# A change to a kernel

A Trainium2 kernel in raw Bass. Each change is traced through the code before it is run; then its result is given, and at the end why.

## The inputs

From the reference program:

~~~python
D_MODEL = 1024
BATCH = 1
SEQ = 256
DEPTH = 2
N_MIXERS = 2
D_FF = 4 * D_MODEL
NORM_EPS = 1e-6
GLA_HEADS = 4
GLA_DK = D_MODEL // 2 // GLA_HEADS
GLA_DV = D_MODEL // GLA_HEADS
GLA_GATE_RANK = 16
GLA_TAU = 16.0
GLA_CHUNK = 64
GLA_IN = 2 * GLA_HEADS * GLA_DK + 2 * D_MODEL + GLA_GATE_RANK
DIFF_HEADS = 8
DIFF_DH = D_MODEL // DIFF_HEADS // 2
DIFF_DV = 2 * DIFF_DH
DIFF_IN = 3 * D_MODEL
ROPE_THETA = 500000.0
ROPE_DIM = DIFF_DH // 4
Q_BLOCK = 128
N_GLA = (DEPTH + 1) // 2
N_DIFF = DEPTH // 2
EPS = 1e-6
BLOCK = 128
RET_HEADS = D_MODEL // 256
RET_DK = 256
RET_DV = 2 * RET_DK
RET_QK = RET_HEADS * RET_DK
RET_V = RET_HEADS * RET_DV
RET_IN = 2 * RET_QK + 2 * RET_V
ROPE_BASE = 10000.0
SB_HEADS = D_MODEL // 64
SB_DH = 64
SB_IN = 3 * SB_HEADS * SB_DH
D_FF_2 = 2816
CONV_W = 3
_drawn_inputs = setup_inputs
def setup_inputs(seed=0):
    out = dict(first_inputs(seed))
    for name, value in second_inputs(seed + 1).items():
        if name != "x":
            out[name + "_2"] = value
    return out
def setup_inputs(seed=0):
    import zlib
    import numpy as np
    out = dict(_drawn_inputs(seed))
    spreads = {}
    factors = {'gla_b_a': 3.28,
     'gla_b_r': 8.0,
     'gla_norm_g': 3.488,
     'diff_subln_g': 3.161,
     'sb_norm_2': 5.107,
     'ffn_norm_2': 3.095,
     'ffn_conv_b_2': 3.135,
     'final_norm_2': 2.82}
    for name, (base, spread) in spreads.items():
        noise = np.random.default_rng([zlib.crc32(name.encode()), seed]).standard_normal(out[name].shape)
        drawn = base * np.exp(spread * noise) if base else spread * noise
        out[name] = __import__('jax').numpy.asarray(drawn.astype(out[name].dtype))
    for name, factor in factors.items():
        out[name] = (out[name] * factor).astype(out[name].dtype)
    return out
~~~

## The kernel

This version passes the check below. Parts that the changes do not touch are left out, as marked.

~~~python
import math
import numpy as np
import concourse.bass as bass
from concourse import mybir
from contextlib import ExitStack
P = 128
T = 256
TT = T // P
D = 1024
KT = D // P
DEPTH = 2
F_MLP = 4 * D
EPS = 1e-6
GH_, GDK, GDV, GCH = 4, 128, 256, 64
GRANK, GTAU = 16, 16.0
DH_, DDH, DDV = 8, 64, 128
ROPE_DIM, ROPE_THETA = 16, 500000.0
# ... lines 18 to 22 left out
NSLOT = 4
CHUNK = 2048
LAMBDA_INIT = 0.8 - 0.6 * math.exp(-0.3)
NEG = -2.0 ** 100
ROUND = 1.5 * 2.0 ** 23
# ... lines 28 to 34 stand in the diff
C_DQ = C_M0 + 2 * UNITS
C_DK, C_DV, C_DO = C_DQ + 4, C_DQ + 8, C_DQ + 12
C_M1 = C_DQ + 16
C_RQ = C_M1 + 2 * UNITS
C_RK, C_RV, C_RG, C_RO = C_RQ + 4, C_RQ + 8, C_RQ + 16, C_RQ + 24
C_F0 = C_RQ + 32
C_SQ = C_F0 + 3 * GROUPS
# ... lines 42 to 44 left out
SH_T, SC_T, SH_C, SC_C, GA_T, GA_C = range(6)
PART_OF = [0, 1, 3, 4, 2, 5]
ROW_GATES = (GA_T, 6 + GA_T, 6 + GA_C)
ADA_PARTS = 6 * DEPTH
ADA_STEPS = ADA_PARTS * KT
ADA_RING = 4
COL_C = 0
COL_ADAB = COL_C + KT
# ... lines 53 to 58 left out
NCOL = COL_CONV + 2 * 2 * FT * (CONV + 1)
# ... lines 60 to 62 left out
S_CAUS = S_SCAN + T
# ... lines 64 to 66 left out
S_INVF = S_NO + P
S_ONE = S_INVF + ROPE_DIM // 2
S_HALF = S_ONE + 1
NSHP = S_HALF + 8
# ... lines 71 to 78 left out
def build(nc, x_d, pos_d, stream_d, ada_d, cols_d, shp_d, retc_d, wa_d, wa2_d, br_d, gng_d, lam_d, sub_d,
# ... lines 80 to 85 left out
    with ctx:
# ... lines 87 to 97 left out
        acc = sb("acc", [P, D])
        ada_offset = nc.sbuf_base
        ada = sb("ada", [P, ADA_RING, D])
        cols = sb("cols", [P, NCOL])
        shp = sb("shp", [P, NSHP])
        mod = sb("mod", [P, ADA_PARTS * KT])
# ... lines 104 to 148 left out
        hid_hi = at("hid_hi", 7168, [2, 2, T], f32r)
        hid_lo = at("hid_lo", 8192, [2, 2, T], f32r)
# ... lines 151 to 185 left out
        ps = ctx.enter_context(nc.psum_tensor("ps", [P, 8, 512], f32))
# ... lines 187 to 193 left out
        ada_more = [sem(f"ada_more{i}") for i in range(ADA_RING)]
        ada_half = sem("ada_half")
        ada_step = sem("ada_step")
        ada_pe = sem("ada_pe")
        srow_done = sem("srow_done")
        ada_mm = sem("ada_mm")
        mod_done = sem("mod_done")
# ... lines 201 to 217 left out
        fc_tr = sem("fc_tr")
        hh_done = sem("hh_done")
        hl_done = sem("hl_done")
# ... lines 221 to 253 left out
        relu_done = sem("relu_done")
        sqh_done = sem("sqh_done")
        hid_done = sem("hid_done")
# ... lines 257 to 264 left out
        dtr_act = sem("dtr_act")
# ... lines 266 to 297 left out
        sq_done = sem("sq_done")
        rqk_done = sem("rqk_done")
        block = ctx.enter_context(nc.Block())
        (TR_N0, TR_GO, TR_N1, TR_N2, TR_DO, TR_N3, TR_N4, TR_RA, TR_RB, TR_N5, TR_N6, TR_N7) = range(12)
# ... lines 302 to 317 left out
        def split_of(stage, t, b):
            return HL_BASE[stage] + 4 * t + b + 1
# ... lines 320 to 323 left out
        def early_slot(s):
            r = s - ADA_RING
            if 0 <= r < 2 * NSLOT:
                return raw[:, r // 2, (r % 2) * D:(r % 2 + 1) * D], early_in[r], 16
            return ada[:, s % ADA_RING, :], ada_in[s % ADA_RING], 16 if s < ADA_RING else 32
        def slot_visit(c):
            return c if isinstance(c, tuple) else (c % NSLOT, c // NSLOT)
# ... lines 331 to 340 stand in the diff
            return (4, 6, 2)[p % 3]
        def bcast(ap, n):
# ... lines 343 to 345 left out
        def _(sp):
            sp.dma_start(cols[:, :], cols_d).then_inc(cols_in, 16)
            for s in range(2 * KT):
                part, k = s % 2, s // 2
                if s >= ADA_RING + 2 * NSLOT:
                    if part:
                        sp.wait_ge(ada_pe, (s - 2 * NSLOT - ADA_RING) // 2 + 1)
                    else:
                        sp.wait_ge(ada_step, s - 2 * NSLOT - ADA_RING + 2)
                if s == 2:
                    sp.dma_start(x[:, :, :], x_d).then_inc(x_in, 16)
                if s == 3:
                    sp.dma_start(shp[:, :], shp_d).then_inc(shp_in, 16)
                first = (part * KT + k) * P
                place, landed, _ = early_slot(s)
                sp.dma_start(place, ada_d[first:first + P, :]).then_inc(landed, 16)
            for c in range(NSLOT):
                sp.wait_ge(ada_step, ADA_RING + 2 * c + 2)
                sp.wait_ge(ada_pe, ADA_RING // 2 + c + 1)
                sp.dma_start(raw[:, c, :], stream_d[c * P:(c + 1) * P, :]).then_inc(raw_in[c], 16)
            with sp.Fori(1, NCHUNK // NSLOT) as i:
                for s in range(NSLOT):
                    sp.wait_ge(lo_done[s], i)
                    sp.dma_start(raw[:, s, :], stream_d[bass.ds((i * NSLOT + s) * P, P), :]).then_inc(raw_in[s], 16)
# ... lines 370 to 378 left out
        def _(pool):
# ... lines 380 to 394 left out
            def ada_load(s):
                pool.wait_ge(ada_step, s - ADA_RING + 1)
                pool.dma_start(ada[:, s % ADA_RING, :], ada_d[s * P:(s + 1) * P, :]).then_inc(ada_more[s % ADA_RING], 16)
# ... lines 398 to 402 left out
            pool.wait_ge(hl_done, 4)
            pool.memset(g_q[:, :, :, :, :], 0.0).then_inc(qzero, 1)
            for s in range(2 * KT + ADA_RING, 5 * KT):
                ada_load(s)
            pool.wait_ge(*y_read(Y_GR, 3))
            gate_bias(0)
            for h in range(GH_):
# ... lines 410 to 423 stand in the diff
                inverse_rms(stat[:, 1, 2 * h:2 * h + 2], stat[:, 0, 2 * h:2 * h + 2], 2, DDV).then_inc(drs, 1)
            for s in range(10 * KT + 6 + ADA_RING, 11 * KT + ADA_RING):
                ada_load(s)
            norm(3)
            gate_bias(2)
            for s in range(11 * KT + ADA_RING, ADA_STEPS):
                ada_load(s)
            pool.wait_ge(ada_step, ADA_STEPS)
            pool.dma_start(retc[:, :], retc_d).then_inc(retc_in, 16)
            pool.wait_ge(ada_mm, ADA_PARTS)
            pool.dma_start(acc[:, :], fg_d).then_inc(fg_in, 16)
            for t in range(TT):
                pool.wait_ge(mean_done, TT * 4 + t + 1)
                pool.tensor_tensor(rstd[:, 4 + 2 * t:6 + 2 * t], ssq[:, 10 + 2 * t:12 + 2 * t],
                                   shp[:, S_HALF:S_HALF + 2], ALU.pow).then_inc(rstd_done, 1)
            pool.dma_start(acc[:, :], fn_d).then_inc(fn_in, 16)
# ... lines 440 to 445 left out
        def _(act):
            ac = Count(act_chain)
            def hi(c):
                if not isinstance(c, tuple) and c >= NCHUNK:
                    return
                s, v = slot_visit(c)
                act.wait_ge(raw_in[s], v * 16 + 16)
                if isinstance(c, tuple) or v:
                    act.wait_ge(used[s], v)
                act.activation(w_hi[:, s, :], raw[:, s, :], ACT.Copy).then_inc(hi_done[s], 1)
            def square(x_count, n, dst=sq_out):
# ... lines 457 to 459 left out
                part = slice(half * 512, (half + 1) * 512)
                act.activation(dst[:, t, part], x[:, t, part], ACT.Square, scale=D ** -0.5,
                               accum_out=ssq[:, 2 * half + t:2 * half + t + 1]).then_inc(ssq_done, 1)
            def square_scaled(n):
                t, half = n // 2, n % 2
                act.wait_ge(xf_done, n + 1)
                part = slice(half * 512, (half + 1) * 512)
                act.activation(sq_fg[t][:, half, :], xn[:, t, part], ACT.Square, scale=D ** -0.5,
                               accum_out=ssq[:, 6 + 2 * half + t:7 + 2 * half + t]).then_inc(ssq_done, 1)
            def norm_tile(stage, t, scale_col, bias_col):
                for b in range(4):
                    if b % 2 == 0:
                        act.wait_ge(tr_done, 4 * stage + 2 * t + b // 2 + 1)
                    for kt in (2 * b, 2 * b + 1):
                        src = ps[:, 4 + 2 * t + kt // 4, (kt % 4) * P:(kt % 4 + 1) * P]
                        last = act.activation(h32[:, kt, t * P:(t + 1) * P], src, ACT.Identity,
                                              bias=bias_col(kt) if bias_col else 0.0, scale=scale_col(kt))
                    last.then_inc(hh_done, 1)
# ... lines 478 to 546 left out
            act.activation(maskr[:, P:4 * P], shp[:, S_CAUS:S_CAUS + 3 * P], ACT.Copy).then_inc(mask_done, 1)
# ... lines 548 to 558 left out
            act.activation(g_t[:, :, :], g_t[:, :, :], ACT.Ln, bias=shp[:, S_ONE:S_ONE + 1]).then_inc(ln_done, 1)
# ... lines 560 to 588 left out
            hi(C_M0)
            hi(C_M0 + 1)
            act.wait_ge(gsc_done, 2)
            boundary(1, X_GLA, TR_N1, lambda kt: gsc[:, KT + kt:KT + kt + 1],
# ... lines 593 to 626 stand in the diff
                     lambda kt: mod[:, (6 + SH_T) * KT + kt:(6 + SH_T) * KT + kt + 1], C_DQ)
            def d_features(dst, n):
                for b in range(4):
                    act.wait_ge(dtr, n + b + 1)
                    act.activation(dst[:, 2 * b:2 * b + 2, :].rearrange("p k t -> p (k t)"), ps[:, 4 + b, :],
                                   ACT.Copy).then_inc(dtr_act, 1)
            for c in range(C_DQ, C_DQ + 3):
# ... lines 634 to 780 left out
        def _(dve):
# ... lines 782 to 785 left out
            def lo(c):
                if not isinstance(c, tuple) and c >= NCHUNK:
                    return
                s, v = slot_visit(c)
                dve.wait_ge(hi_done[s], v + 1)
                dve.tensor_tensor(w_lo[:, s, :], raw[:, s, :], w_hi[:, s, :].bitcast(f32), ALU.subtract)\
                    .then_inc(lo_done[s], 1)
            def add_step(s, k, place, landed, fill, inc=1):
                dve.wait_ge(landed, fill)
                for half, done in ((slice(0, 512), ada_half), (slice(512, D), ada_step)):
                    rows, ck = place[:, half], csil[:, k:k + 1]
                    if k == 0:
                        dve.tensor_scalar(acc[:, half], rows, ck, None, ALU.mult).then_inc(done, inc)
                    else:
                        dve.wait_ge(done, s)
                        dve.scalar_tensor_tensor(acc[:, half], rows, ck, acc[:, half], ALU.mult, ALU.add)\
                            .then_inc(done, inc)
            def steps(first, n):
                for s in range(first, first + n):
                    if s % KT == 0:
                        dve.wait_ge(ada_mm, s // KT)
                    add_step(s, s % KT, ada[:, s % ADA_RING, :], ada_more[s % ADA_RING], 16 * ((s - 2 * KT) // ADA_RING + 1))
            def finish_part(p, bank):
                dve.wait_ge(ada_mm, p + 1)
                dve.tensor_tensor(mod[:, p * KT:(p + 1) * KT], ps[:, bank, 0:KT],
                                  cols[:, COL_ADAB + p * KT:COL_ADAB + (p + 1) * KT], ALU.add).then_inc(mod_done, 1)
# ... lines 812 to 827 left out
            def norm_split(stage):
                for b in range(4):
# ... lines 830 to 833 left out
                    dve.tensor_tensor(h_lo[:, pair, :], h32[:, pair, :], h_hi[:, pair, :].bitcast(f32), ALU.subtract)\
                        .then_inc(hl_done, 1)
            def split_tile(stage, t, first, n):
                for b in range(first, first + n):
                    part = slice(2 * b, 2 * b + 2), slice(t * P, (t + 1) * P)
                    dve.wait_ge(hh_done, split_of(stage, t, b))
                    link(dve.tensor_copy(h_hi[:, *part], h32[:, *part]))
                    dve.tensor_tensor(h_lo[:, *part], h32[:, *part], h_hi[:, *part].bitcast(f32), ALU.subtract)\
                        .then_inc(hl_done, 1)
            def split_stage(stage, dst, src_hi):
                for b in range(4):
                    dve.wait_ge(hh_done, HL_BASE[stage] + b + 1)
                    dve.tensor_tensor(dst[:, 2 * b:2 * b + 2, :].rearrange("p k t -> p (k t)"), ps[:, 4 + b, :],
                                      src_hi[:, 2 * b:2 * b + 2, :].rearrange("p k t -> p (k t)").bitcast(f32),
                                      ALU.subtract).then_inc(hl_done, 1)
            def make_diag(p):
                dve.wait_ge(mod_done, p + 1)
                for kt in range(KT):
                    last = dve.tensor_scalar(diag[:, kt, :], ident, mod[:, p * KT + kt:p * KT + kt + 1], None, ALU.mult)
                last.then_inc(diag_done, 1)
            def row_gate(n):
                dve.wait_ge(ada_mm, ROW_GATES[n] + 1)
                dve.wait_ge(gate_in, 16 * (n + 1))
                for j in range(2):
                    half = slice(j * 512, (j + 1) * 512)
                    last = dve.tensor_tensor(row[:, half], row[:, half], ps[:, 6 + j, :], ALU.subtract)
                last.then_inc(mod_done, 1)
# ... lines 861 to 867 left out
            def add_plain(y, b):
                dve.wait_ge(*y_written(y, b))
                half = slice((b % 2) * 512, (b % 2 + 1) * 512)
                dve.tensor_tensor(x[:, b // 2, half], x[:, b // 2, half], ps[:, b, :], ALU.add).then_inc(x_done, 1)
            def boundary(add, y, k, stage, c0):
                add(y, 0)
                add(y, 1)
                norm_mean(k, 0)
                scale_tile(k, 0)
                add(y, 2)
                split_tile(stage, 0, 0, 3)
                add(y, 3)
# ... lines 880 to 887 stand in the diff
            def angles():
                dve.wait_ge(small_in, 16 * 7)
                link(dve.tensor_copy(stat[:, 0, 0:TT], posi[:, :]))
                for t in range(TT):
                    last = dve.tensor_scalar(ang[:, 0, t, :], shp[:, S_INVF:S_INVF + 8], stat[:, 0, t:t + 1], None,
# ... lines 893 to 922 left out
            dve.tensor_reduce(lamc[:, 0:2], lamp[:, :, :], AX, ALU.add).then_inc(lam_sum, 1)
# ... lines 924 to 994 left out
            for b in range(2):
                dve.wait_ge(sc_mm, b + 1)
                dve.tensor_tensor(g_sm[:, 2 * b:2 * b + 2, :, :].rearrange("p h t k -> p (h t) k"),
                                  ps[:, 4 + b, :].rearrange("p (a k) -> p a k", a=4),
                                  bcast(shp[:, S_GLAM:S_GLAM + P], 4), ALU.mult).then_inc(sm_done, 1)
            def state(h):
# ... lines 1001 to 1008 left out
                dve.scalar_tensor_tensor(st[:, 2, :], st[:, 1, :], el[:, 4 * h + 2:4 * h + 3], kv[2],
                                         ALU.mult, ALU.add).then_inc(st_done, 1)
# ... lines 1011 to 1013 left out
            for b in range(4):
                dve.wait_ge(*y_written(Y_GR, b))
                half = slice((b % 2) * 512, (b % 2 + 1) * 512)
                dve.tensor_tensor(g_r[:, b // 2, half], ps[:, b, :], row[:, half], ALU.add).then_inc(y_dve, 1)
# ... lines 1018 to 1034 left out
            steps(4 * KT + 4, 4)
            lo(C_GO + 4)
            norm_scale(1, SC_C)
            lo(C_GO + 5)
# ... lines 1039 to 1095 stand in the diff
            def rotate(q, done):
                v = q[:, :, :].rearrange("p t (g k) -> p t g k", k=DDH)
                x1, x2 = v[:, :, :, 0:8], v[:, :, :, 8:16]
# ... lines 1099 to 1107 left out
                each(ALU.mult, r[1], a2, sin)
                each(ALU.mult, r[2], a2, cos)
                link(each(ALU.mult, r[3], a1, sin))
# ... lines 1111 to 1140 stand in the diff
                m = d_st[:, r, 0, :].rearrange("p (i t) -> p i t", i=2)
                dve.tensor_reduce(m[:, :, 1], ps[:, b:b + 2, 0:2 * P], AX, ALU.max, negate=True)
                dve.tensor_reduce(m[:, :, 0], ps[:, b:b + 2, 2 * P:3 * P], AX, ALU.max, negate=True).then_inc(ds_max, 1)
            def d_combine(h):
                r, par = h % 3, h % 2
# ... lines 1146 to 1187 left out
            steps(10 * KT + 6, 2)
            lo(C_DO + 4)
            norm_scale(3, 6 + SC_C)
            lo(C_DO + 5)
# ... lines 1192 to 1198 stand in the diff
                t, half = b // 2, slice((b % 2) * 512, (b % 2 + 1) * 512)
                dve.wait_ge(x_done, X_M1 - 3 + b)
                dve.tensor_tensor(xn[:, t, half], x[:, t, half], acc[:, half], ALU.mult).then_inc(xf_done, 1)
            def both_means(t):
                dve.wait_ge(ssq_done, ssq_before(4) + 4 * t + 4)
                link(dve.scalar_tensor_tensor(ssq[:, 10 + 2 * t:11 + 2 * t], ssq[:, t:t + 1], EPS, ssq[:, 2 + t:3 + t],
                                              ALU.add, ALU.add))
                link(dve.scalar_tensor_tensor(ssq[:, 11 + 2 * t:12 + 2 * t], ssq[:, 10 + 2 * t:11 + 2 * t], EPS,
                                              ssq[:, 6 + t:7 + t], ALU.mult, ALU.add))
                dve.tensor_tensor(ssq[:, 11 + 2 * t:12 + 2 * t], ssq[:, 11 + 2 * t:12 + 2 * t], ssq[:, 8 + t:9 + t],
                                  ALU.add).then_inc(mean_done, 1)
# ... lines 1210 to 1229 left out
            for n in range(2 * RH_):
                dst, h = (r_q, n) if n < RH_ else (r_k, n - RH_)
                dve.wait_ge(*((fc_tr, 2 * 2 + n + 1) if n < 2 else multiplied(C_RQ + n)))
# ... lines 1233 to 1271 left out
            def ffn(layer, c0):
                def earlier_taps(g, value):
                    G = GROUPS * layer + g
                    dve.wait_ge(cv_act if value else cg_act, G + 1)
# ... lines 1276 to 1283 left out
                    last.then_inc(cv_dve if value else cg_dve, 1)
                c = c0 + 4
                for g in range(GROUPS):
                    G = GROUPS * layer + g
                    par = g % 2
                    earlier_taps(g, 0)
                    lo(c)
                    earlier_taps(g, 1)
# ... lines 1292 to 1297 stand in the diff
                    lo(c + 1)
                    c += 2
                    if 0 < g < GROUPS - 1:
# ... lines 1301 to 1306 left out
            def s_soft(p):
# ... lines 1308 to 1310 left out
                dve.scalar_tensor_tensor(s_b[:, p % 3, 1, :, :], ps[:, s_bank(p):s_bank(p) + 2, 0:3 * P], 0.0,
                                         s_b[:, p % 3, 0, :, :], ALU.max, ALU.add).then_inc(spm, 1)
# ... lines 1313 to 1338 left out
        def _(pe):
            def chunk_ready(c):
                s, v = slot_visit(c)
                pe.wait_ge(hi_done[s], v + 1)
                pe.wait_ge(lo_done[s], v + 1)
                return s
            def rows(c, lhs_hi, lhs_lo, start, stop, bank_free=None):
                s = chunk_ready(c)
                def step(k, t, n, p):
                    first = start and k == 0 and p == 0
                    if first and bank_free:
                        pe.wait_ge(*bank_free(2 * t + n))
                    lhs = (lhs_hi, lhs_hi, lhs_lo)[p](k, t)
                    w = (w_hi, w_lo, w_hi)[p][:, s, k * D + n * 512:k * D + (n + 1) * 512]
                    return pe.matmul(ps[:, 2 * t + n, :], lhs, w, start=first, stop=stop and k == 1 and p == 2)
                if stop:
                    for t in range(TT):
                        for n in range(2):
                            for k in range(2):
                                for p in range(3):
                                    last = step(k, t, n, p)
                            if 2 * t + n < 3:
                                last.then_inc(y_part, 1)
                else:
                    for k in range(2):
                        for t in range(TT):
                            for p in range(3):
                                for n in range(2):
                                    last = step(k, t, n, p)
                last.then_inc(used[s], 1)
            def last_two(a, b, lhs, ready, between):
                slots = chunk_ready(a), chunk_ready(b)
                for t in range(TT):
                    for n in range(2):
                        for second, s in enumerate(slots):
                            if t == n == 0 and second:
                                pe.wait_ge(*ready)
                            for k in range(2):
                                high, low = lhs(second, k, t)
                                for p in range(3):
                                    w = (w_hi, w_lo, w_hi)[p][:, s, k * D + n * 512:k * D + (n + 1) * 512]
                                    last = pe.matmul(ps[:, 2 * t + n, :], (high, high, low)[p], w, start=False,
                                                     stop=second == k == 1 and p == 2)
                            if t == n == 1 and not second:
                                last.then_inc(used[s], 1)
                                between()
                        if 2 * t + n < 3:
                            last.then_inc(y_part, 1)
                last.then_inc(used[slots[1]], 1)
            def norm_tile(k, t):
                pe.wait_ge(nd_done, TT * k + t + 1)
                for kt in range(KT):
                    last = pe.transpose(ps[:, 4 + 2 * t + kt // 4, (kt % 4) * P:(kt % 4 + 1) * P],
                                        xn[:, t, kt * P:(kt + 1) * P], ident)
                    if kt % 4 == 3:
                        last.then_inc(tr_done, 1)
            def first_two(c0, k, stage, i):
                slots = chunk_ready(c0), chunk_ready(c0 + 1)
                for t in range(TT):
                    for second, s in enumerate(slots):
                        for kt in range(KT):
                            if not second and kt % 2 == 0:
                                pe.wait_ge(hl_done, split_of(stage, t, kt // 2))
# ... lines 1402 to 1408 left out
                            if second and t == 1 and kt == 1:
                                turn(i, 0)
                        last.then_inc(used[s] if t else fc_mm, 1)
            def turn(i, which):
                pe.wait_ge(fc_done, 4 * i + 3 + which)
                for f in range(2):
                    for t in range(TT):
                        last = pe.transpose(ps[:, 4 + which, f * T + t * P:f * T + (t + 1) * P],
# ... lines 1417 to 1436 stand in the diff
                def lhs(second, k, t):
                    kt = 2 * (i0 + second) + k
                    return hb[:, kt, t * P:(t + 1) * P], lb[:, kt, t * P:(t + 1) * P]
                return lhs
            def h_rows(c, i, n, bank_free=None, hb=h_hi, lb=h_lo, fresh=None):
                kt = 2 * (i % 4)
                if fresh is not None:
# ... lines 1444 to 1452 stand in the diff
                        wh, wl = w_hi[:, s, first:first + P], w_lo[:, s, first:first + P]
                        pe.matmul(out, wh, h_hi[:, kt, :], start=kt == 0, stop=False)
                        pe.matmul(out, wh, h_lo[:, kt, :], start=False, stop=False)
                        last = pe.matmul(out, wl, h_hi[:, kt, :], start=False, stop=kt == KT - 1)
                last.then_inc(used[s], 1)
            def transposes(stage, src, ready):
                for b in range(4):
                    pe.wait_ge(*ready(b))
                    if stage == TR_RB:
                        pe.wait_ge(hl_done, HL_BASE[TR_RA] + b + 1)
# ... lines 1463 to 1477 left out
            def sum_part(p, bank):
                pe.wait_ge(ada_step, max(p + 1, 2) * KT)
                if p:
                    pe.wait_ge(mod_done, p)
                for j in range(KT):
                    last = pe.matmul(ps[:, bank, j:j + 1], acc[:, j * P:(j + 1) * P], shp[:, S_ONE:S_ONE + 1],
                                     start=True, stop=True)
                last.then_inc(ada_mm, 1)
            def gate():
# ... lines 1487 to 1491 left out
            def row_gate(n):
                pe.wait_ge(ada_step, (ROW_GATES[n] + 1) * KT)
                for j in range(2):
                    last = pe.matmul(ps[:, 6 + j, :], shp[:, S_NO:S_NO + P], acc[:, j * 512:(j + 1) * 512],
                                     start=True, stop=True)
                last.then_inc(ada_mm, 1)
            pe.wait_ge(csil_done, 1)
            for k in range(KT):
                place, landed, fill = early_slot(2 * k + 1)
# ... lines 1501 to 1552 left out
            pe.wait_ge(mod_done, 4)
# ... lines 1554 to 1560 left out
            def chunk_states(h):
# ... lines 1562 to 1568 left out
                for c, out in enumerate((ps[:, b, 0:GDV], ps[:, b + 1, 0:GDV], ps[:, b, GDV:2 * GDV])):
                    part = slice((c % 2) * GCH, (c % 2 + 1) * GCH)
# ... lines 1571 to 1591 left out
            h_rows(C_GO, 0, 4, fresh=TR_GO)
            h_rows(C_GO + 1, 1, 4, fresh=TR_GO)
            pe.wait_ge(hl_done, HL_BASE[TR_GO + 1])
# ... lines 1595 to 1641 stand in the diff
                        pe.wait_ge(dtr_act, b + 1)
                    for j in range(2):
                        for t in range(TT):
                            kt = 2 * b + j
                            last = pe.transpose(ps[:, 4 + b, j * T + t * P:j * T + (t + 1) * P],
# ... lines 1647 to 1667 stand in the diff
            def d_scores(h):
                if h >= 3:
# ... lines 1670 to 1681 left out
            pe.wait_ge(dtr_act, 8)
# ... lines 1683 to 1685 left out
            for h in range(DH_):
                par = h % 2
# ... lines 1688 to 1700 left out
                pe.matmul(o(1), d_at[:, par, 0:P], v(0), start=True, stop=False)
                pe.matmul(o(1), d_at[:, par, P:2 * P], v(1), start=False, stop=True)
                pe.matmul(o(0), d_at[:, par, 2 * P:3 * P], v(0), start=True, stop=True).then_inc(do_mm, 1)
            transposes(TR_DO, d_o, lambda b: (o_done, GH_ + 2 * b + 2))
            h_rows(C_DO, 0, 4, fresh=TR_DO)
            h_rows(C_DO + 1, 1, 4, fresh=TR_DO)
# ... lines 1707 to 1713 stand in the diff
                    pe.wait_ge(c_dve, N_C_RET + n - 3)
                cols_chunk(C_RQ + n, 4 + n % 4)
                if n == 2:
                    turn(2, 1)
            for i in range(4):
                h_rows(C_RV + i, i, 4)
# ... lines 1720 to 1747 left out
            pe.wait_ge(hl_done, HL_BASE[TR_RA + 1])
# ... lines 1749 to 1757 left out
            pe.wait_ge(hl_done, HL_BASE[TR_RB] + 3)
            last_two(C_RO + 6, C_RO + 7, h_pair(2), (hl_done, HL_BASE[TR_RB + 1]), lambda: norm_tile(5, 0))
            def ffn(layer, c0, stage):
                B = GROUPS * layer
                def up(g, value):
                    if g >= 2:
                        pe.wait_ge(cv_dve if value else cg_dve, B + g - 1)
                    cols_chunk(ffn_chunk(c0, g, value), 4 + 2 * (g % 2) + value)
# ... lines 1766 to 1780 stand in the diff
                done = 2 * UNITS + B + GROUPS
                pe.wait_ge(hid_done, done - 1)
                last_two(ffn_chunk(c0, GROUPS - 2, 2), ffn_chunk(c0, GROUPS - 1, 2), hidden, (hid_done, done),
                         (lambda: norm_tile(6, 0)) if layer == 0 else (lambda: None))
# ... lines 1785 to 1846 left out
def shape_constants():
    shp = np.zeros((P, NSHP), np.float32)
# ... lines 1849 to 1852 left out
    shp[:, S_CAUS:S_CAUS + 2 * P] = np.tile(np.where(c <= r, 0.0, NEG), 2)
# ... lines 1854 to 1872 left out
def stream(inputs):
    def cols(w, first, n):
        w = w[:, first:first + n].reshape(KT, P, n // 256, 256)
        return list(w.transpose(2, 1, 0, 3).reshape(n // 256, P, CHUNK))
    def rows(w, first=0, n=D):
        w = w[:, first:first + n]
        k = w.shape[0] // 256
        return list(w.reshape(k, 2, P, n).transpose(0, 2, 1, 3).reshape(k, P, CHUNK))
    out = []
    g = inputs["gla_w_in"][0]
    hk = GH_ * GDK
# ... lines 1884 to 1893 stand in the diff
    out += mlp(1)
    r = inputs["ret_w_in_2"][0]
    qk = RH_ * RDK
    out += cols(r, 0, qk) + cols(r, qk, qk)
    for n in range(4):
        out += rows(r, 2 * qk + n * D)
    out += rows(inputs["ret_w_out_2"][0])
    def ffn(layer):
# ... lines 1902 to 1910 stand in the diff
    out += ffn(1)
    assert len(out) == NCHUNK
    return np.concatenate(out, axis=0)
def kernel(**inputs):
# ... lines 1915 to 1923 left out
    cols = np.concatenate([per_feature(a[n]) for n in ("c", "ada_b", "norm_g", "ret_norm_2", "ffn_norm_2", "sb_norm_2",
# ... lines 1925 to 1927 left out
    shp, retc = shape_constants()
# ... lines 1929 to 1954 left out
~~~

## The check

Each version is built for the chip and then run in the instruction-level simulator with its race detector on. The run must end, and the outputs must be finite and agree with the reference within bounds. A version can fail by a data race, a semaphore race, a deadlock, NaN or inf, wrong values, a read of memory that it has not written, or a refusal by the build. The simulator fills memory that was never written with NaN and refuses most reads of bytes that still belong to an earlier tile. The race detector takes semaphore waits and drains, with what follows from them, as order. Queue order serves between TensorE's matmuls and transposes, except in the row-tile case below; on another engine it does not order a compute instruction's write after an earlier compute instruction's read, whatever the distance. It also counts as data races, when nothing orders them, two engines on one PSUM bank and 32-partition quadrant, reads included; two matmuls from different row tiles of one tiling mode into one bank and quadrant; and two Pool instructions in which different Q7 cores both read or both write the same 16 partitions, the cores being counted from each operand's start partition. A wait on an engine's compute instruction covers its earlier compute instructions. Most reads of SBUF or PSUM bytes last written under another tensor's name are refused, padding included.

## Change 1, to the kernel above

~~~diff
--- before.py
+++ after.py
@@ -28,7 +28,7 @@
 TURN = (6.28125, 0.0019350051879882812, 3.0199159819e-07)
 PI32 = 3.1415925
 UNITS = F_MLP // 256
-MLP_UNROLL, MLP_BODIES = 4, 3
+ADA_IN_MLP = {u: (2, 3, 3)[(u - 1) % 3] for u in range(1, 13)}
 GROUPS = FT // 2
 C_GV, C_GQ, C_GK, C_GR, C_GO = 0, 4, 6, 8, 12
 C_M0 = 16
@@ -331,10 +331,14 @@
         def multiplied(c):
             s, v = slot_visit(c)
             return used[s], v + 1
+        def mlp_up(c0, u):
+            return c0 + u if u < 2 else c0 + 2 * u - 2
+        def mlp_down(c0, u):
+            return c0 + 2 * u + 3 if u < UNITS - 2 else c0 + UNITS + u
         def ffn_chunk(c0, g, part):
             if part == 2:
-                return c0 + 3 * GROUPS - 1 if g == GROUPS - 1 else ffn_chunk(c0, g + 1, 1) + 1
-            return c0 + (part if g == 0 else 3 * g - 1 + part)
+                return c0 + 3 * GROUPS - (GROUPS - g) if g >= GROUPS - 3 else ffn_chunk(c0, g + 1, 1) + 1
+            return c0 + (part if g == 0 else 3 * g - 1 + part - (g == GROUPS - 1))
         def d_bank(h):
             return (2, 4, 6)[h % 3]
         def s_bank(p):
@@ -410,14 +414,11 @@
                 pool.wait_ge(gsq_done, 2 * h + 2)
                 inverse_rms(stat[:, 1, 2 * h:2 * h + 2], stat[:, 0, 2 * h:2 * h + 2], 2, GDV).then_inc(grs_done, 1)
             norm(1)
-            with pool.Fori(0, MLP_BODIES) as i:
-                for k in range(KT):
-                    pool.wait_ge(ada_step, i * KT + (5 * KT + k - ADA_RING + 1))
-                    pool.dma_start(ada[:, k % ADA_RING, :], ada_d[bass.ds((i * KT + (5 * KT + k)) * P, P), :])\
-                        .then_inc(ada_more[k % ADA_RING], 16)
+            for s in range(5 * KT, 9 * KT + ADA_RING):
+                ada_load(s)
             norm(2)
             gate_bias(1)
-            for s in range(8 * KT, 10 * KT + 6 + ADA_RING):
+            for s in range(9 * KT + ADA_RING, 10 * KT + 6 + ADA_RING):
                 ada_load(s)
             for h in range(DH_):
                 pool.wait_ge(do_act, h + 1)
@@ -593,34 +594,24 @@
                      lambda kt: mod[:, SH_C * KT + kt:SH_C * KT + kt + 1], C_M0, 0, ACT.Relu)
             def mlp(layer, c0):
                 B = UNITS * layer
-                def unit(u, par, later, landed):
-                    act.wait_ge(*landed)
-                    if later:
-                        act.wait_ge(hid_done, u - 1)
+                for u in range(UNITS):
+                    par = u % 2
+                    act.wait_ge(*((fc_tr, 2 * layer + u + 1) if u < 2 else multiplied(mlp_up(c0, u))))
+                    if u >= 2:
+                        act.wait_ge(hid_done, B + u - 1)
                     act.activation(m_r[:, par, :], ps[:, 4 + par, :], ACT.Relu).then_inc(relu_done, 1)
-                    act.wait_ge(relu_done, u + 1)
+                    if u >= 2:
+                        hi(mlp_up(c0, u) + 4)
+                        act.wait_ge(*multiplied(mlp_down(c0, u - 2)))
+                    act.wait_ge(relu_done, B + u + 1)
                     act.activation(hid_hi[:, par, :, :].rearrange("p f t -> p (f t)"), m_r[:, par, :], ACT.Square)\
                         .then_inc(sqh_done, 1)
-                unit(B, 0, False, (fc_tr, 2 * layer + 1))
-                unit(B + 1, 1, False, (fc_tr, 2 * layer + 2))
-                hi(c0 + 4)
-                hi(c0 + 5)
-                hi(c0 + 6)
-                with act.Fori(0, MLP_BODIES) as it:
-                    for j in range(MLP_UNROLL):
-                        c = c0 + 3 + 2 * j
-                        unit(it * MLP_UNROLL + (B + 2 + j), j % 2, True, multiplied((c % NSLOT, it * 2 + c // NSLOT)))
-                        for c in (c + 4, c + 5):
-                            hi((c % NSLOT, it * 2 + c // NSLOT))
-                c = c0 + 7 + 2 * MLP_UNROLL * MLP_BODIES
-                for i in range(2 + MLP_UNROLL * MLP_BODIES, UNITS):
-                    unit(B + i, i % 2, True, multiplied(c - 4))
-                    if layer == 0 and i == UNITS - 1:
+                    if layer == 0 and u == UNITS - 1:
                         gate_row()
-                    hi(c)
-                    if i < UNITS - 1:
-                        hi(c + 1)
-                    c += 2
+                    if u < 2:
+                        hi(c0 + 4 + u)
+                    else:
+                        hi(mlp_up(c0, u) + 5)
             mlp(0, C_M0)
             act.wait_ge(gsc_done, 3)
             boundary(2, X_M0, TR_N2, lambda kt: gsc[:, 2 * KT + kt:2 * KT + kt + 1],
@@ -880,8 +871,11 @@
                 split_tile(stage, 0, 3, 1)
                 norm_mean(k, 1)
                 scale_tile(k, 1)
+                if k == 2:
+                    lo(c0 + 2)
                 split_tile(stage, 1, 0, 4)
-                lo(c0 + 2)
+                if k != 2:
+                    lo(c0 + 2)
                 lo(c0 + 3)
             def early_step(k):
                 add_step(2 * k, k, *early_slot(2 * k), 2)
@@ -1039,57 +1033,37 @@
             row_gate(0)
             dve.wait_ge(mod_done, GA_T + 1)
             boundary(add_gated, Y_GOUT, 1, TR_N1, C_M0)
-            def mlp(layer, c0, with_ada):
+            def mlp(layer, c0):
                 B = UNITS * layer
-                def unit(u, par):
-                    dve.wait_ge(relu_done, u + 1)
+                part = 5
+                for u in range(UNITS):
+                    par = u % 2
+                    dve.wait_ge(relu_done, B + u + 1)
                     dve.tensor_tensor(m_sq[:, par, :], m_r[:, par, :], m_r[:, par, :], ALU.mult).then_inc(sq_done, 1)
-                    dve.wait_ge(sq_done, u + 1)
-                    dve.wait_ge(sqh_done, u + 1)
+                    if u >= 2:
+                        lo(mlp_up(c0, u) + 4)
+                    dve.wait_ge(sq_done, B + u + 1)
+                    dve.wait_ge(sqh_done, B + u + 1)
                     dve.tensor_tensor(hid_lo[:, par, :, :].rearrange("p f t -> p (f t)"), m_sq[:, par, :],
                                       hid_hi[:, par, :, :].rearrange("p f t -> p (f t)").bitcast(f32), ALU.subtract)\
                         .then_inc(hid_done, 1)
-                unit(B, 0)
-                if layer == 1:
-                    steps(11 * KT, 2)
-                unit(B + 1, 1)
-                lo(c0 + 4)
-                lo(c0 + 5)
-                if layer == 1:
-                    steps(11 * KT + 2, 3)
-                lo(c0 + 6)
-                if layer == 1:
-                    steps(11 * KT + 5, 3)
-                with dve.Fori(0, MLP_BODIES) as it:
-                    for j in range(MLP_UNROLL):
-                        unit(it * MLP_UNROLL + (B + 2 + j), j % 2)
-                        for q in range(2):
-                            c = c0 + 7 + 2 * j + q
-                            lo((c % NSLOT, it * 2 + c // NSLOT))
-                            if with_ada and j < 2:
-                                for k in (4 * j + 2 * q, 4 * j + 2 * q + 1):
-                                    if k == 0:
-                                        dve.wait_ge(ada_mm, it + 5)
-                                    add_step(it * KT + (5 * KT + k), k, ada[:, k % ADA_RING, :],
-                                             ada_more[k % ADA_RING],
-                                             it * 32 + 16 * ((3 * KT + k) // ADA_RING + 1))
-                    if with_ada:
-                        dve.wait_ge(ada_mm, it + 6)
-                        dve.tensor_tensor(mod[:, bass.ds(it * KT + 5 * KT, KT)], ps[:, 6, 0:KT],
-                                          cols[:, bass.ds(it * KT + (COL_ADAB + 5 * KT), KT)], ALU.add)\
-                            .then_inc(mod_done, 1)
-                c = c0 + 7 + 2 * MLP_UNROLL * MLP_BODIES
-                if layer == 0:
-                    make_diag(GA_C)
-                for i in range(2 + MLP_UNROLL * MLP_BODIES, UNITS):
-                    unit(B + i, i % 2)
-                    if layer == 1 and i == UNITS - 2:
+                    if u < 2:
+                        lo(c0 + 4 + u)
+                    else:
+                        lo(mlp_up(c0, u) + 5)
+                    if layer == 0 and u in ADA_IN_MLP:
+                        if u > 1 and u % 3 == 1:
+                            finish_part(part, 6)
+                            part = part + 1
+                        steps(part * KT + (0, 2, 5)[(u - 1) % 3], ADA_IN_MLP[u])
+                    if layer == 0 and u == 13:
+                        finish_part(part, 6)
+                        make_diag(GA_C)
+                    if layer == 1 and 3 <= u < 7:
+                        steps(11 * KT + 2 * (u - 3), 2)
+                    if layer == 1 and u == UNITS - 2:
                         row_gate(2)
-                    lo(c)
-                    if i < UNITS - 1:
-                        lo(c + 1)
-                    c += 2
-            mlp(0, C_M0, True)
+            mlp(0, C_M0)
             norm_scale(2, 6 + SC_T)
             dve.wait_ge(gate_done, 1)
             boundary(add_gated, Y_M0, 2, TR_N2, C_DQ)
@@ -1111,30 +1085,24 @@
                 each(ALU.subtract, a1, r[0], r[1])
                 each(ALU.add, a2, r[2], r[3]).then_inc(done, 1)
                 dve.wait_ge(done, 1)
-            for e in range(3):
+            for e in range(4):
                 lo(C_DQ + e + 4)
-                steps(8 * KT + 2 * e, 2)
-            lo(C_DQ + 7)
-            steps(8 * KT + 6, 2)
+                steps(9 * KT + 2 * e, 2)
             dve.wait_ge(rope_done, 1)
             dve.wait_ge(*(y_read(Y_DQ, 3)))
             rotate(d_q, rope_q)
             for e in range(4):
                 lo(C_DK + e + 4)
                 if e == 1:
-                    finish_part(8, 4)
-                    steps(9 * KT, 4)
+                    finish_part(9, 4)
+                    steps(10 * KT, 2)
                 if e > 1:
-                    steps(9 * KT + 2 * e, 2)
+                    steps(10 * KT + 2 * e - 2, 2)
             dve.wait_ge(*(y_read(Y_DK, 3)))
             rotate(d_k, rope_k)
             for e in range(4):
                 if e < 3:
                     lo(C_DV + e + 4)
-                if e == 0:
-                    finish_part(9, 4)
-                if e < 2:
-                    steps(10 * KT + 3 * e, 3)
             def d_maxima(h):
                 dve.wait_ge(ds_mm, h + 1)
                 b, r = d_bank(h), h % 3
@@ -1192,7 +1160,7 @@
             row_gate(1)
             dve.wait_ge(mod_done, 6 + GA_T + 1)
             boundary(add_gated, Y_DOUT, 3, TR_N3, C_M1)
-            mlp(1, C_M1, False)
+            mlp(1, C_M1)
             dve.wait_ge(mod_done, 6 + GA_C + 1)
             def add_final(b):
                 add_gated(Y_M1, b)
@@ -1292,6 +1260,8 @@
                     dve.wait_ge(cv_dve, G + 1)
                     dve.wait_ge(fsilu, G + 1)
                     link(dve.tensor_tensor(f_p[:, par, :, :], f_cv[:, par, 0, :, :], f_cv[:, par, 1, :, :], ALU.mult))
+                    if g >= 2:
+                        dve.wait_ge(*multiplied(ffn_chunk(c0, g - 2, 2)))
                     link(dve.tensor_copy(hid_hi[:, par, :, :], f_p[:, par, :, :]))
                     dve.tensor_tensor(hid_lo[:, par, :, :], f_p[:, par, :, :], hid_hi[:, par, :, :].bitcast(f32),
                                       ALU.subtract).then_inc(hid_done, 1)
@@ -1417,20 +1387,20 @@
                                             fc[:, which, t, f * P:(f + 1) * P], ident)
                 last.then_inc(fc_tr, 1)
             def first_rows(a, k, stage):
-                slots = chunk_ready(a), chunk_ready(a + 1)
                 for t in range(TT):
-                    for second, s in enumerate(slots):
-                        pe.wait_ge(hl_done, split_of(stage, t, second))
+                    for i in range(3):
+                        s = (a + i) % NSLOT if t else chunk_ready(a + i)
+                        pe.wait_ge(hl_done, split_of(stage, t, i))
                         for kk in range(2):
-                            kt = 2 * second + kk
+                            kt = 2 * i + kk
                             high, low = h_hi[:, kt, t * P:(t + 1) * P], h_lo[:, kt, t * P:(t + 1) * P]
                             for p in range(3):
                                 for n in range(2):
                                     w = (w_hi, w_lo, w_hi)[p][:, s, kk * D + n * 512:kk * D + (n + 1) * 512]
                                     last = pe.matmul(ps[:, 2 * t + n, :], (high, high, low)[p], w,
                                                      start=kt == p == 0, stop=False)
-                            if second and t == kk == 0:
-                                norm_tile(k, 1)
+                        if i == 1 and t == 0:
+                            norm_tile(k, 1)
                         if t:
                             last.then_inc(used[s], 1)
             def h_pair(i0, hb=h_hi, lb=h_lo):
@@ -1444,9 +1414,11 @@
                     pe.wait_ge(hl_done, HL_BASE[fresh] + (4 if fresh in NORM_STAGES else 0) + i % 4 + 1)
                 rows(c, lambda k, t: hb[:, kt + k, t * P:(t + 1) * P], lambda k, t: lb[:, kt + k, t * P:(t + 1) * P],
                      i == 0, i == n - 1, bank_free)
-            def cols_chunk(c, bank):
+            def cols_chunk(c, bank, between=None):
                 s = chunk_ready(c)
                 for f in range(2):
+                    if f and between:
+                        between()
                     out = ps[:, bank, f * T:(f + 1) * T]
                     for kt in range(KT):
                         first = kt * T + f * P
@@ -1595,47 +1567,32 @@
             pe.wait_ge(mod_done, GA_T)
             row_gate(0)
             last_two(C_GO + 2, C_GO + 3, h_pair(2), (hl_done, HL_BASE[TR_GO + 1]), lambda: norm_tile(1, 0))
-            def mlp(layer, c0, with_ada, stage):
+            def mlp(layer, c0, stage):
                 B = UNITS * layer
-                def up(u, par, c):
-                    pe.wait_ge(relu_done, u - 1)
-                    cols_chunk(c, 4 + par)
-                def down(u, par, c, start, stop):
-                    pe.wait_ge(hid_done, u + 1)
-                    rows(c, lambda k, t: hid_hi[:, par, k, t * P:(t + 1) * P],
-                         lambda k, t: hid_lo[:, par, k, t * P:(t + 1) * P], start, stop)
+                def down(u):
+                    par = u % 2
+                    pe.wait_ge(hid_done, B + u + 1)
+                    rows(mlp_down(c0, u), lambda k, t: hid_hi[:, par, k, t * P:(t + 1) * P],
+                         lambda k, t: hid_lo[:, par, k, t * P:(t + 1) * P], u == 0, False)
                 first_two(c0, 1 + 2 * layer, stage, layer)
-                down(B, 0, c0 + 2, True, False)
-                turn(layer, 1)
-                with pe.Fori(0, MLP_BODIES) as it:
-                    for j in range(MLP_UNROLL):
-                        u = it * MLP_UNROLL + (B + 2 + j)
-                        c = c0 + 3 + 2 * j
-                        up(u, j % 2, (c % NSLOT, it * 2 + c // NSLOT))
-                        if with_ada and j == MLP_UNROLL - 1:
-                            pe.wait_ge(ada_step, it * KT + 6 * KT)
-                            pe.wait_ge(mod_done, it + 5)
-                            for k in range(KT):
-                                last = pe.matmul(ps[:, 6, k:k + 1], acc[:, k * P:(k + 1) * P],
-                                                 shp[:, S_ONE:S_ONE + 1], start=True, stop=True)
-                            last.then_inc(ada_mm, 1)
-                        down(u + (-1), (j + 1) % 2, ((c + 1) % NSLOT, it * 2 + (c + 1) // NSLOT), False, False)
-                c = c0 + 3 + 2 * MLP_UNROLL * MLP_BODIES
-                for i in range(2 + MLP_UNROLL * MLP_BODIES, UNITS):
-                    up(B + i, i % 2, c)
-                    if layer == 0 and i == UNITS - 1:
+                for u in range(2, UNITS):
+                    if layer == 0 and u >= 5 and u % 3 == 2:
+                        sum_part(u // 3 + 4, 6)
+                    if layer == 1 and u == UNITS - 2:
+                        row_gate(2)
+                    pe.wait_ge(relu_done, B + u - 1)
+                    cols_chunk(mlp_up(c0, u), 4 + u % 2, (lambda: turn(layer, 1)) if u == 2 else None)
+                    if layer == 0 and u == UNITS - 1:
+                        pe.wait_ge(mod_done, 9)
                         gate()
-                    if layer == 1 and i == UNITS - 2:
-                        row_gate(2)
-                    if i < UNITS - 1:
-                        down(B + i - 1, (i - 1) % 2, c + 1, False, False)
-                    c += 2
+                    down(u - 2)
                 def hidden(second, k, t):
                     par = (UNITS + second) % 2
                     return hid_hi[:, par, k, t * P:(t + 1) * P], hid_lo[:, par, k, t * P:(t + 1) * P]
                 pe.wait_ge(hid_done, B + UNITS - 1)
-                last_two(c - 1, c, hidden, (hid_done, B + UNITS), lambda: norm_tile(2 + 2 * layer, 0))
-            mlp(0, C_M0, True, TR_N1)
+                last_two(mlp_down(c0, UNITS - 2), mlp_down(c0, UNITS - 1), hidden, (hid_done, B + UNITS),
+                         lambda: norm_tile(2 + 2 * layer, 0))
+            mlp(0, C_M0, TR_N1)
             def d_transposes(src, n):
                 for b in range(4):
                     if n:
@@ -1647,21 +1604,17 @@
                                                 src[:, t, kt * P:(kt + 1) * P], ident)
                     last.then_inc(dtr, 1)
             first_rows(C_DQ, 2, TR_N2)
-            for i in range(2, 4):
-                h_rows(C_DQ + i, i, 4, fresh=TR_N2)
+            h_rows(C_DQ + 3, 3, 4, fresh=TR_N2)
             for i in range(4):
                 h_rows(C_DK + i, i, 4, lambda b: y_read(Y_DQ, b))
                 if i == 1:
-                    sum_part(8, 4)
+                    sum_part(9, 4)
             pe.wait_ge(rope_q, 1)
-            pe.wait_ge(mod_done, 9)
+            pe.wait_ge(mod_done, 10)
             d_transposes(d_q, 0)
             h_rows(C_DV, 0, 4, lambda b: y_read(Y_DK, b))
-            pe.wait_ge(dtr_act, 1)
-            sum_part(9, 4)
             h_rows(C_DV + 1, 1, 4)
             pe.wait_ge(rope_k, 1)
-            pe.wait_ge(mod_done, 10)
             d_transposes(d_k, 4)
             h_rows(C_DV + 2, 2, 4)
             h_rows(C_DV + 3, 3, 4)
@@ -1707,7 +1660,7 @@
             pe.wait_ge(hl_done, HL_BASE[TR_DO + 1])
             row_gate(1)
             last_two(C_DO + 2, C_DO + 3, h_pair(2), (hl_done, HL_BASE[TR_DO + 1]), lambda: norm_tile(3, 0))
-            mlp(1, C_M1, False, TR_N3)
+            mlp(1, C_M1, TR_N3)
             first_two(C_RQ, 4, TR_N4, 2)
             for n in range(2, 2 * RH_):
                 if n >= 4:
@@ -1766,15 +1719,16 @@
                 def down(g):
                     pe.wait_ge(hid_done, 2 * UNITS + B + g + 1)
                     rows(ffn_chunk(c0, g, 2), lambda k, t: hid_hi[:, g % 2, k, t * P:(t + 1) * P],
-                         lambda k, t: hid_lo[:, g % 2, k, t * P:(t + 1) * P], g == 0, g == GROUPS - 1)
+                         lambda k, t: hid_lo[:, g % 2, k, t * P:(t + 1) * P], g == 0, False)
                 first_two(c0, 5 + 2 * layer, stage, 3 + 2 * layer)
                 for g in range(1, GROUPS):
                     up(g, 0)
                     if g == 1:
                         turn(3 + 2 * layer, 1)
                     up(g, 1)
-                    if g < GROUPS - 1:
+                    if g < GROUPS - 2:
                         down(g - 1)
+                down(GROUPS - 3)
                 def hidden(second, k, t):
                     par = (GROUPS + second) % 2
                     return hid_hi[:, par, k, t * P:(t + 1) * P], hid_lo[:, par, k, t * P:(t + 1) * P]
@@ -1884,10 +1838,10 @@
     out += rows(g, 2 * hk) + cols(g, 0, hk) + cols(g, hk, hk) + rows(g, 2 * hk + D) + rows(inputs["gla_w_o"][0])
     def mlp(layer):
         up, down = cols(inputs["mlp_w1"][layer], 0, F_MLP), rows(inputs["mlp_w2"][layer])
-        res = [up[0]]
-        for i in range(1, UNITS):
-            res += [up[i], down[i - 1]]
-        return res + [down[-1]]
+        res = up[:2]
+        for i in range(2, UNITS):
+            res += [up[i], down[i - 2]]
+        return res + down[-2:]
     out += mlp(0)
     d = inputs["diff_w_in"][0]
     out += rows(d, 0) + rows(d, D) + rows(d, 2 * D) + rows(inputs["diff_w_o"][0])
@@ -1902,9 +1856,11 @@
         w = inputs["ffn_w_up_2"][layer]
         gate, value, down = cols(w, 0, F_FFN), cols(w, F_FFN, F_FFN), rows(inputs["ffn_w_down_2"][layer])
         res = [gate[0], value[0]]
-        for i in range(1, GROUPS):
+        for i in range(1, GROUPS - 2):
             res += [gate[i], value[i], down[i - 1]]
-        return res + [down[-1]]
+        for i in range(GROUPS - 2, GROUPS):
+            res += [gate[i], value[i]]
+        return res + down[-3:]
     out += ffn(0)
     s = inputs["sb_w_in_2"][0]
     out += cols(s, 0, D) + cols(s, D, D) + rows(s, 2 * D) + rows(inputs["sb_w_out_2"][0])
~~~

### Trace

1. The diff in order.
- Constants: `MLP_UNROLL, MLP_BODIES` go; `ADA_IN_MLP` maps u = 1..12 to 2, 3, 3 steps.
- `mlp_up`, `mlp_down`, `ffn_chunk`: new positions of weight chunks (slot = c % 4).
- Pool: the `Fori` of ada loads is unrolled, through step 9*KT+4.
- ACT `mlp`: unrolled; `hi` calls move; a new wait stands on `multiplied(mlp_down(c0, u - 2))`.
- DVE `boundary`: `lo(c0 + 2)` is earlier for k == 2. DVE `mlp`: unrolled, ada steps spread out. DVE D_Q/D_K/D_V: ada parts move by one. DVE ffn: a new wait before `hid_hi`.
- PE: `first_rows` takes three chunks; `cols_chunk` gains `between`; `mlp` puts down two units behind up; ffn keeps three downs last.
- Host `stream` orders.

2. Do the stream and the index functions agree? UNITS = 16. Stream: up0, up1, then (up i, down i-2) for i = 2..15, then down14, down15. Up i sits at 2+2(i-2) = 2i-2, as `mlp_up` says. Down u, from i = u+2, sits at 2u+3, for u < 14. Down14 is at 30 and down15 at 31; `UNITS + u` gives 30 and 31. They agree.

3. The ffn stream: F = 2816, GROUPS = 11. It starts gate0, value0; g = 1..8 adds three each, so 2 to 25; g = 9 at 26, 27; g = 10 at 28, 29; downs 8, 9, 10 at 30, 31, 32. `ffn_chunk(g, 0)` = 3g-1: g = 9 gives 26, g = 10 gives 29-1 = 28. Value 10 = 29. Part 2: g >= 8 gives 33-(11-g) = 30, 31, 32. For g = 7, chunk(8,1)+1 = 24+1 = 25, which is down7. They agree.

4. PE order in ffn. g = 1..8 issue up, up, down(g-1), so downs 0..7; g = 9 and 10 issue only ups, then `down(GROUPS - 3)` = down 8, then `last_two` on 9 and 10. That is stream order. Does up(10) deadlock on `cv_dve >= B + 9`, which belongs to g = 8's taps? The DVE g loop must reach g = 8 without PE's down 8. The new DVE wait for g = 9 is `multiplied(ffn_chunk(c0, 7, 2))`, down 7, issued before up(9). For g = 10 it is down 8, issued after up(10). Down 8 needs `hid_done` of g = 8 and chunk 30's hi and lo.

5. Who converts chunk 30? DVE: c = c0+4 at g = 0; each g does `lo(c)`, `lo(c+1)`, c += 2, and for 0 < g < 10 more (lines 1301 to 1306 left out, presumably one further). g = 0: 4, 5. g = 1: 6, 7, 8. By end of g: 3g+5, so by g = 8 through 29, and g = 9 takes 30, 31, 32. Now the stall: `lo(c0+30)` waits `hi_done`, hi waits raw and `used` of slot occupant c0+26 (gate 9), which is multiplied. In g = 9, `lo(c)` for 30 needs gate 9, fine; `lo(c+1)` for 31 needs value 9 (27); 32 needs gate 10 (28). Then gate 10 waits `cg_dve >= B + 9`, that is G+1 for g = 8, done. Value 10 at chunk 29, lo'd in g = 8: it needs chunk 25, down 7, used. Down 7 waits `hid_done` for g = 7, done in g = 7. PE: up(8) at 23, 24, down 7 at 25, up(9), up(10). Closes. In g = 10, `lo(c)` = 33 needs 29 (value 10); `lo(c+1)` = 34 sits after hid, needs down 8 at 30, whose `hid_done` g = 8 came long before. The wait on down 8 in DVE g = 10 likewise. Closes.

6. Does the MLP pipeline run? DVE lo order: u = 0: 4; u = 1: 5; u >= 2: 2u+2 before hid, 2u+3 after. Boundary gave 2, 3. PE: up2 at chunk 2, down0 at 3, up3 at 4, down1 at 5, up u at 2u-2, down(u-2) at 2u-1. For u = 2 lo(6) needs chunk 2 used: up2. hi(6) by ACT after relu(2), which follows `multiplied(2)`. lo(7) after hid(2) needs chunk 3 = down0. ACT's `sqh` for u waits `multiplied(mlp_down(u-2))` before overwriting `hid_hi[:, par]`, and this serves DVE's `hid_lo` through `sqh_done`. PE down0 needs hid_done 1 only. PE up4 is chunk 6, up4 needs `relu_done >= B+3`, bank 4. Closes. For u = 15: hi(2*15+2 = 32) and 33 belong to the next section (D_Q 0 and 1). hi(32) needs 28 = up15, hi(33) needs 29 = down13, both before `last_two`. Closes. Then `boundary` does c0+2, c0+3 as chunks 34, 35, needing 30 and 31 multiplied.

7. ACT waits for banks: `m_r[:, par]` rewritten after `hid_done >= B+u-1`, covering unit u-2; `m_sq` rewritten by DVE after its own `hid_lo` at u-2. The second waits nothing on itself: DVE `tensor_tensor(m_sq)` for u overwrites what hid_lo(u-2) read. ACT relu(u) waits `hid_done >= B+u-1`, and DVE waits `relu_done >= B+u+1`, so the order follows transitively. Closes.

8. `hid_hi` at 7168 and reuse in u < 2: the first units have no PE reader of the previous stage pending except older tensors; B = 16 for layer 1, unit 0: under the name `hid_hi` the earlier PE reader was layer 0's last_two, long ordered. Closes.

9. Ada counts. Steps from u = 1: part 5: u = 1 two (40,41), u = 2 three, u = 3 three: 47. u = 4: finish_part(5) then part 6: 48, 49; u = 6 ends 55; u = 7 finish 6, part 7; u = 10 finish 7, part 8; u = 12 ends 71; u = 13 finish 8. PE `sum_part(u // 3 + 4, 6)` at u = 5: 5, u = 8: 6, u = 11: 7, u = 14: 8. DVE at u = 4 waits `ada_mm >= 6` from PE at u = 5's head. PE reaches it after up4 and down2 (needs hid_done 3). Chunk for down2 is 7, lo'd at u = 2. DVE at u = 4 has finished lo(11). That needs down2 at 7: closes. sum_part(5) needs ada_step 48, done at DVE u = 3. DVE u = 13 waits sum_part(8) at PE u = 14, which follows down(11), chunk 25, lo'd at u = 11. Closes.

10. `finish_part` reads bank 6 on DVE; PE rewrites bank 6 after `mod_done >= p`; `gate()` waits `mod_done` 9. mod_done counts: parts plus row gates; finish_part(8) is the ninth. Bank 6 at u = 5: earlier reader in norm tile of stage 1 by ACT, 4+2t+kt//4 = 6, 7 for t = 1, read before `hh_done`; PE waited `hl_done` for split. `turn(0,1)` uses bank 5. With `between` it runs between f = 0 and f = 1 of up2 in bank 4; up2 waited `relu_done >= 1`, so bank 4 is read. fc_tr 2 serves ACT u = 1, whose relu reads bank 5. DVE and ACT at u = 0 do not need it beyond hi(4), used chunk 0. Closes.

11. Pool loads: s up to 9*KT+3 wait `ada_step >= s-3` = 73 at most: s = 75 waits 72 = 9*KT. DVE reaches 72 at u = 12. Then `norm(2)`, later s = 76 on waits 73. The D_Q steps 72..75 use loads 72..75, which need ada_step 69..72. Closes. Loads 76, 77 need 73, 74 after norm(2) and gate_bias(1), both due before. D_Q e = 0..3: 72..79. D_K e = 1: finish 9, 80, 81; e = 2: 82, 83; e = 3: 84, 85. That is 10*KT+6 = 86 ahead, then `steps(10 * KT + 6, 2)`. Counts match. `gate_bias(1)` lies in hidden lines.

12. `finish_part(9, 4)` at D_K e = 1, after lo(C_DK+5), against PE `sum_part(9, 4)` after h_rows(C_DK+1), needing ada_step 80. Bank 4 then: norm tile 2's ACT reads precede. PE `mod_done >= 10` precedes d_transposes into bank 4. Closes.

13. `first_rows`: three chunks a, a+1, a+2 ready inside t = 0. Chunk a+2 needs `lo(c0 + 2)`, which DVE issues in boundary for k == 2 after `scale_tile(2, 1)` and before `split_tile(stage, 1)`. `lo(34)` needs slot 34%4 = 2, `hi(34)` on ACT, and `used` of chunk 30 from `last_two`, at t = n = 1 before `norm_tile(2,0)`. Where does ACT call hi(34)? In ACT `boundary`, left out. If hi(34) came after norm_tile of t = 1, then the loop would close: ACT norm t = 1 needs PE `tr_done` of `norm_tile(k, 1)`, which PE issues after i = 1 of t = 0, before a+2. So PE reaches norm_tile(k,1) without chunk a+2; it needs nd_done from scale_tile(2,1), before the lo. Then ACT norm t = 1 proceeds, and hi(34) follows either way. DVE split t = 1 comes after. PE's i = 2 needs split_of(t = 0, b = 2), done. No cycle.

14. In t = 1, `s = (a + i) % NSLOT` reuses ready slots and `used` fires only there. `h_rows(C_DQ + 3, 3, 4)` follows. The start flag `kt == p == 0` is true for i = 0, kk = 0. Bank 4 + norm tile is 6, 7 and rows fill 0..3. Do banks 0..3 have their gating `y_part`-reads done? `split_of` implies DVE's adds. Closes.

15. Layer 1: `row_gate(2)` on PE before up14 needs ada_step 96; DVE steps 88..95 run at u = 3..6, waiting `ada_mm >= 11`, row gates included as before. PE row gate writes banks 6, 7; DVE reads at u = 14 after its hid. PE row_gate(2) lies before up14. The steps at u = 3 start with k = 0 overwriting `acc` after `ada_mm >= 11`. Part 10 is row gate 1, ROW_GATES[1] = 6. Closes. For layer 0, the row gate left `mod_done` values as before.

16. Forecast: the counts and slots agree throughout. The riskiest new access is `hid_hi` rewritten two units later, closed by `act.wait_ge(*multiplied(mlp_down(c0, u - 2)))`; the ffn twin is closed by its DVE wait. Hidden `hi` calls for the ffn order stay unseen. A pass is expected.

Verdict before the run: it passes the check (chance of passing: 77 in 100).

### Result

The version passed the check.

## Why change 1 passed

A near version deadlocked:

~~~text
DeadlockException: Deadlock detected!
simulate(): machine quiescent with 24 timeline(s) still parked — deadlock:
  core 0 I-13465: parked on SemWait { wait: SyncWait { sync_type: semaphore, id: 109, ant_name: Some("lo_done1"), wait_mode: sem_ge_reg, wait_value: None, wait_reg: Some("SP_SP___fori_150_i_snap_153") }, receive_overhead_ns: 0 }
  core 0 I-2961: parked on SemWait { wait: SyncWait { sync_type: semaphore, id: 156, ant_name: Some("hh_done"), wait_mode: sem_ge_imm, wait_value: Some(21), wait_reg: None }, receive_overhead_ns: 7 }
[cut]
~~~

From that version to this one:

~~~diff
--- before.py
+++ after.py
@@ -611,5 +611,5 @@
                     if u < 2:
                         hi(c0 + 4 + u)
-                    elif u < UNITS - 1:
+                    else:
                         hi(mlp_up(c0, u) + 5)
             mlp(0, C_M0)
@@ -872,6 +872,9 @@
                 norm_mean(k, 1)
                 scale_tile(k, 1)
+                if k == 2:
+                    lo(c0 + 2)
                 split_tile(stage, 1, 0, 4)
-                lo(c0 + 2)
+                if k != 2:
+                    lo(c0 + 2)
                 lo(c0 + 3)
             def early_step(k):
@@ -1047,5 +1050,5 @@
                     if u < 2:
                         lo(c0 + 4 + u)
-                    elif u < UNITS - 1:
+                    else:
                         lo(mlp_up(c0, u) + 5)
                     if layer == 0 and u in ADA_IN_MLP:
@@ -1385,7 +1388,7 @@
                 last.then_inc(fc_tr, 1)
             def first_rows(a, k, stage):
-                slots = [chunk_ready(a + i) for i in range(4)]
                 for t in range(TT):
-                    for i, s in enumerate(slots):
+                    for i in range(3):
+                        s = (a + i) % NSLOT if t else chunk_ready(a + i)
                         pe.wait_ge(hl_done, split_of(stage, t, i))
                         for kk in range(2):
@@ -1396,5 +1399,5 @@
                                     w = (w_hi, w_lo, w_hi)[p][:, s, kk * D + n * 512:kk * D + (n + 1) * 512]
                                     last = pe.matmul(ps[:, 2 * t + n, :], (high, high, low)[p], w,
-                                                     start=kt == p == 0, stop=kt == KT - 1 and p == 2)
+                                                     start=kt == p == 0, stop=False)
                         if i == 1 and t == 0:
                             norm_tile(k, 1)
@@ -1602,4 +1605,5 @@
                     last.then_inc(dtr, 1)
             first_rows(C_DQ, 2, TR_N2)
+            h_rows(C_DQ + 3, 3, 4, fresh=TR_N2)
             for i in range(4):
                 h_rows(C_DK + i, i, 4, lambda b: y_read(Y_DQ, b))
~~~

The place where it could most easily have broken is the MLP-to-`C_DQ` handover. PE's `first_rows` waits for weight chunks before it issues `norm_tile(k, 1)`, which everything for the second row tile needs. The rule, from the code: everything PE awaits before `norm_tile(k, 1)` must be done by some engine, and must not depend on it.

Two arrangements keep this. First, `else:` at u = 15 converts `mlp_up(c0, 15) + 5` = c0 + 33 = `C_DQ + 1` = 49, slot 1. Second, PE takes chunks one by one and does `norm_tile(k, 1)` after i = 1. Chunk `C_DQ + 2` is awaited only at i = 2, and DVE issues its `lo(c0 + 2)` before `split_tile(stage, 1, 0, 4)`.

The near version broke both. `elif u < UNITS - 1` skipped chunk 49, and the printed DVE boundary converts only c0 + 2 and c0 + 3. SP parked on `lo_done1` fits that (likely at i = 13; the register value is not printed). `slots = [chunk_ready(a + i) for i in range(4)]` also stood ahead of `norm_tile`, while `lo(c0 + 2)` followed the split of tile 1: a cycle by itself, not run alone. The wait on `hh_done` 21 is likely that split.

On a chip. No chip run of this version is shown, and a pass in the simulator leaves that open.

The trace in hindsight. The forecast was right. Step 13 decided it, with step 6 placing chunk 33 at u = 15.

False steps:
- Step 1, "through step 9*KT+4": that range end is exclusive, so the last is 9*KT+3 = 75.
- Step 11, "73 at most": 75 - 4 + 1 = 72, as its next words say.
- Step 15, "ROW_GATES[1] = 6": 6 + `GA_T` = 10.

None changes a conclusion. Step 5 guessed the third `lo` per group in left-out lines; step 13 handled ACT's left-out `hi(34)` under either order. Step 8 asserted the earlier readers' order without quoting a line. The pass settles these for the simulator.

To carry over. When a kernel makes one engine await more weight chunks at a stage boundary, check that each chunk is still converted by someone, and that no conversion awaited before a transpose sits behind work that needs that transpose.
